# A change to a kernel

A Trainium2 kernel in raw Bass. Each change is traced through the code before it is run; then its result is given, and at the end why.

## The inputs

From the reference program:

~~~python
D_MODEL = 1024
BATCH = 1
SEQ = 256
DEPTH = 2
GRID_W = 64
CTX_LEN = 256
HEAD_DIM = 64
ATTN_SCALE = HEAD_DIM ** -0.5
BLOCK = 128
N_MIX_HEADS = D_MODEL // HEAD_DIM
A_HEADS = N_MIX_HEADS // 2
A_KV_HEADS = A_HEADS // 4
A_WINDOW = 128
B_HEADS = N_MIX_HEADS - A_HEADS
NA_KH_MAX = 8
NA_KW = 16
NA_QCOLS = 16
NA_KCOLS = 32
C_HEADS = D_MODEL // (2 * HEAD_DIM)
C_VDIM = 2 * HEAD_DIM
ROPE_THETA = 10000.0
ROPE_AXIS_DIM = HEAD_DIM // 2
FF_DIM = 256 * math.ceil(8 * D_MODEL / (3 * 256))
N_EXPERTS = 8
TOP_K = 2
EXPERT_FF = 7 * D_MODEL // 2
LN_EPS = 1e-5
N_EVEN = (DEPTH + 1) // 2
N_ODD = DEPTH // 2
DN_ALPHA = (2 * DEPTH) ** 0.25
DN_BETA = (8 * DEPTH) ** -0.25
MASK_VALUE = -1e30
A_Q = A_HEADS * HEAD_DIM
A_KV = A_KV_HEADS * HEAD_DIM
B_W = B_HEADS * HEAD_DIM
AB_SPLITS = [A_Q, A_Q + A_KV, A_Q + 2 * A_KV, A_Q + 2 * A_KV + B_W, A_Q + 2 * A_KV + 2 * B_W]
AB_IN = A_Q + 2 * A_KV + 3 * B_W
AB_OUT = A_Q + B_W
C_QK = C_HEADS * 2 * HEAD_DIM
~~~

The reference program's inputs, by name, type and shape:

~~~text
x: float32 [1, 256, 1024]
c: float32 [1, 1024]
ctx: float32 [1, 256, 1024]
c_ctx: float32 [1024]
w_mod: float32 [2, 1024, 6144]
b_mod: float32 [2, 6144]
ln_g: float32 [2, 2, 1024]
ln_b: float32 [2, 2, 1024]
w_in_ab: float32 [1, 1024, 2304]
w_out_ab: float32 [1, 1024, 1024]
sink_a: float32 [1, 8]
rpb_b: float32 [1, 8, 15, 31]
w_in_c: float32 [1, 1024, 3072]
w_out_c: float32 [1, 1024, 1024]
lam_c: float32 [1, 4, 64]
subln_c: float32 [1, 128]
w_ffn_up: float32 [1, 1024, 5632]
w_ffn_down: float32 [1, 2816, 1024]
w_router: float32 [1, 1024, 8]
w_exp_up: float32 [1, 8, 1024, 7168]
w_exp_down: float32 [1, 8, 3584, 1024]
~~~

## The kernel

This version passes the check below. Parts that the changes do not touch are left out, as marked.

~~~python
import math
from contextlib import ExitStack
import numpy as np
import concourse.bass as bass
from concourse import mybir
F32 = mybir.dt.float32
F32R = mybir.dt.float32r
U32 = mybir.dt.uint32
I32 = mybir.dt.int32
ALU = mybir.AluOpType
ACT = mybir.ActivationFunctionType
AX = mybir.AxisListType
P = 128
D = 1024
KT = D // P
SEQ = 256
CTX = 256
BLK = 4
TOK = BLK * P
DEPTH = 2
# ... lines 21 to 36 left out
EPS = 1e-5
ALPHA = (2 * DEPTH) ** 0.25
# ... lines 39 to 51 left out
C_ID, C_ROT, C_MA, C_MB, C_COS, C_SIN, C_IOTA, C_ADD = 0, 128, 256, 768, 832, 1088, 1344, 1352
C_ALL = 1354
NS = 3
# ... lines 55 to 83 left out
    half = HD // 2
# ... lines 85 to 116 left out
def trunk(nc, x, ctx_in, vecs, consts, item_consts, w_mod, ln_g, ln_b, w_in_ab, w_out_ab, sink_a, rpb, w_in_c,
          w_out_c, lam_c, subln, w_up, w_down, w_router, w_eup, w_edown, out):
    ctx = ExitStack()
    with ctx:
        base = 16512
        def sb(name, shape, dt, off):
            return nc.alloc_sbuf_tensor_at(name, shape, dt, offset=base + off)
        def sem(name):
            return ctx.enter_context(nc.semaphore(name))
        K = 1024
        X = sb("X", [P, BLK, D], F32, 0)
# ... lines 128 to 133 left out
        CN = sb("CN", [P, C_ALL], F32, 112 * K)
# ... lines 135 to 143 left out
        SM = sb("SM", [P, 384], F32, o); o += 1536
        IDX = sb("IDX", [P, 2, 8], U32, o); o += 64
        R0 = 125 * K
# ... lines 147 to 159 left out
        VR = sb("VR", [112, P], F32, R0 + 62 * K)
        VRN = sb("VRN", [48, P], F32, R0 + 62 * K + 512)
        ZP = sb("ZP", [B_HEADS * DR, ZL + 1], F32, R0 + 64 * K)
        GT = sb("GT", [P, FT, TOK], F32, R0)
        GH = sb("GH", [P, 2, 4, TOK], F32R, R0 + 44 * K)
        GL = sb("GL", [P, 2, 4, TOK], F32R, 16 * K)
        T = sb("T", [P, 2, 512], F32, R0 + 60 * K)
        GATE = sb("GATE", [P, 2, D], F32, R0 + 64 * K)
        LNR = sb("LNR", [P, 2, D], F32, R0 + 72 * K)
        TMP = sb("TMP", [P, 512], F32, R0 + 80 * K)
        WR = sb("WR", [P, KT, LANE], F32, 113 * K)
        LSUM = sb("LSUM", [P, SEQ], F32, R0 + 48 * K)
        NST = EFT // 4
        up_order = [(0, "g", 0), (0, "g", 1), (1, "g", 0), ("big", "g", 0),
                    (1, "g", 1), (2, "g", 0), (2, "g", 1), ("big", "g", 1),
# ... lines 175 to 181 stand in the diff
        big_at = [q for q, o in enumerate(order) if o[0] == "big"]
        small_at = [q for q, o in enumerate(order) if o[0] != "big"]
        assert CPI % MRING == 0 and len(big_at) == BPI and 2 * MOD_PRE % RING == 0
        FS = sb("FS", [P, KT, NS * LANE], F32, 0)
        SEL = sb("SEL", [P, 2, 640], F32, 3 * K)
        GA = sb("GA", [P, EFT, BIG], F32, 16 * K)
        HE = sb("HE", [P, KT, BIG], F32R, 44 * K)
        LE = sb("LE", [P, KT, BIG], F32R, 52 * K)
        FE = sb("FE", [P, KT, BIG], F32, 52 * K)
        TH = sb("TH", [P, 2, 4, BIG], F32R, 44 * K)
# ... lines 192 to 199 stand in the diff
        LNR3 = sb("LNR3", [P, 2, D], F32, 92 * K)
        GS = sb("GS", [P, NS, EFT, LANE], F32, R0 + 40 * K)
        o = R0 + 40 * K + 4 * NS * EFT * LANE
        MT = sb("MT", [P, 2, 512], F32, o); o += 4096
        AF = sb("AF", [P, 2, 512], F32, o); o += 4096
        TL = sb("TL", [P, 2, 4, BIG], F32R, o - 8192)
        SSIL = sb("SSIL", [P, NS, P], F32, o); o += 4 * NS * P
        assert o <= R0 + 60 * K
        CM = sb("CM", [P, CM_ALL], F32, R0 + 60 * K)
        o = R0 + 60 * K + 4 * CM_ALL + (-4 * CM_ALL) % 32
# ... lines 210 to 212 left out
        YA = sb("YA", [P, 2, 512], F32, o); o += 4096
        YS = sb("YS", [P, NS, 512], F32, o); o += 6144
        assert o <= R0 + 82624, o - R0
        o = 112 * K + 512 + 5 * 2 * P * 4
        ACC = [sb(f"ACC{i}", [P, 512], F32, at) for i, at in enumerate((108 * K, 110 * K, R0 + 82624, o))]
# ... lines 218 to 228 left out
        ST6 = SM[:, 96:144].rearrange("p (b s) -> p b s", b=4)
        MV = SM[:, 144:152].rearrange("p (b s) -> p b s", b=4)
        SV = SM[:, 152:156]
        SQ = SM[:, 156:160]
        RS = SM[:, 160:164]
# ... lines 234 to 247 left out
        PS = ctx.enter_context(nc.psum_tensor("PS", [P, 8, 512], F32))
# ... lines 249 to 263 left out
        for nh in range(2):
# ... lines 265 to 267 left out
        for st in range(FT // 2):
# ... lines 269 to 272 left out
        for nh, u, nk, k0 in units:
# ... lines 274 to 279 left out
        for nh in range(2):
# ... lines 281 to 283 left out
        for nh in range(2):
# ... lines 285 to 356 left out
        s_gate = sem("gate_rows_ready")
        s_lnr = sem("norm_rows_landed")
        s_lnr3 = sem("last_norm_rows_landed")
        s_yps = sem("sublayer_out_in_psum")
        s_yread = sem("sublayer_out_read")
        s_var = sem("variance_ready")
        s_std = sem("deviation_ready")
        s_rs = sem("norm_scale_ready")
        s_xh = sem("normalised_block")
        s_ln = sem("norm_block_done")
# ... lines 367 to 389 left out
        s_sel = sem("small_token_selection_ready")
        s_selb = sem("big_token_selection_ready")
# ... lines 392 to 400 left out
        s_bused = sem("big_chunk_used")
# ... lines 402 to 412 left out
        s_smul = sem("small_product_ready")
        s_y = sem("expert_out_copied")
        s_gtp = sem("return_matrix_in_psum")
        s_gtc = sem("return_matrix_ready")
# ... lines 417 to 422 stand in the diff
        s_dve = sem("vector_chain")
        groups = [[(b, g) for b in range(4) for g in range(4)], [(b, g) for b in (2, 3) for g in range(4)]]
        NG0 = len(groups[0])
        assert MOD_ATT <= NG0 - 3 and MOD_PRE + MOD_ATT + sum(MOD_DOWN) == DEPTH * NB_MOD
# ... lines 427 to 442 left out
        ln_before = [0, 4, 8, 10, 12]
# ... lines 444 to 540 left out
        def small_used(who, what, st, h, i):
            return s_sused, i * SPI + (SPI + small_at.index(order.index((who, what, st, h))) + 1)
# ... lines 543 to 546 left out
        def _(sp):
            sp.dma_start(VR[:, :], vecs[0:112, :]).then_inc(s_const, 16)
            sp.dma_start(VRN[:, :], vecs[112:160, :]).then_inc(s_const, 16)
            sp.dma_start(CN[:, :], consts).then_inc(s_const, 16)
            def load_mod(m):
                l, nb, kh = m // N_MOD, m // 2 % NB_MOD, m % 2
                sp.dma_start(raw("mod", m), w_mod[l, nb, kh]).then_inc(landed("mod", m)[0], 16)
            for c in range(2 * MOD_PRE):
                if c >= RING:
                    sp.wait_ge(s_modused, c - RING + 1)
                load_mod(c)
            order_of = {v: k for k, v in pos.items()}
            for what, c in loads:
                before, cb = order_of[pos[what, c] - RING]
                sp.wait_ge(s_lo if before == "weight" else s_modused, cb + 1)
                if what == "mod":
                    load_mod(c)
                else:
                    kind, src = chunks[c]
                    sp.dma_start(kview(kind, raw(what, c)), src).then_inc(landed(what, c)[0], 16)
            sp.wait_ge(s_lo, C_MOE)
            last_i = last_load(sp)
            def load_experts(i, phase):
# ... lines 570 to 572 left out
                for q, (who, what, st, h) in enumerate(order):
                    if (what == "d") != (phase == "down"):
                        continue
                    if q >= MRING or not isinstance(i, int):
                        sp.wait_ge(*chunk_used(q - MRING, i))
                    if what == "d":
                        src = w_edown[bass.ds(e[who], 1), h, st]
                    else:
                        src = w_eup[bass.ds(e[who], 1), int(what == "u"), st, h]
                    sp.dma_start(expert_raw(q), src.rearrange("e p n -> p (e n)")).then_inc(s_mland[q % MRING], 16)
            load_experts(0, "up")
            with sp.Fori(0, last_i) as i:
                load_experts(i, "down")
                load_experts(i + 1, "up")
            load_experts(last_i, "down")
# ... lines 588 to 597 stand in the diff
            gp.memset(ZERO[:, :], 0.0).then_inc(s_zero, 1)
            gp.memset(ST[:, :, 2:LANE], 0.0).then_inc(s_stz, 1)
            for b in range(2):
                gp.dma_start(X[:, b, :], ctx_in[0, b * P:(b + 1) * P, :]).then_inc(s_x, 16)
                gp.dma_start(X[:, 2 + b, :], x[0, b * P:(b + 1) * P, :]).then_inc(s_x, 16)
# ... lines 603 to 622 left out
            for p in range(3):
                if p % 2 == 0:
                    gp.wait_ge(s_otr, 16 if p == 0 else 20)
                else:
                    gp.wait_ge(s_ln, ln_before[p])
# ... lines 628 to 634 left out
            gp.wait_ge(s_sel, 1)
            for part in range(4):
                gp.memset(ACC[part][:, :], 0.0).then_inc(s_ini, 1)
        @block.tensor
        def _(pe):
            mm = nc.tensor.matmul
# ... lines 641 to 661 left out
            def mod_rows(n0, n1, bank):
# ... lines 663 to 669 left out
                mod_columns(n1 - 1, bank).then_inc(s_modcol, 1)
# ... lines 671 to 673 left out
            def h_phase(h):
# ... lines 675 to 678 left out
                else:
                    pe.wait_ge(s_ln, ln_before[h])
# ... lines 681 to 687 left out
            def h_halves(h):
                for half in range(2):
                    for j in range(2):
                        b = 2 * half + j
                        pe.wait_ge(s_xh, ln_before[h - 1] + b + 1)
                        if j == 0:
                            pe.wait_ge(s_yread, y_read[h - 1] + 4 + 2 * half + 2)
                        for dt in range(KT):
                            bank, at = half_place(half, dt)
# ... lines 697 to 700 left out
            def gates(p):
                l, seg = p // 2, 2 if p % 2 == 0 else 5
                for s, st in ((0, 1), (1, 0)) if l == 0 else ((1, 0),):
                    for half in range(2):
                        for j in range(4):
                            col = MODC[:, l, seg * 8 + half * 4 + j, st:st + 1].to_broadcast([P, P])
                            last = nc.tensor.transpose(PS[:, gate_bank(p, s, half), j * P:(j + 1) * P], col, ident)
                        last.then_inc(s_gps, 1)
# ... lines 709 to 893 left out
            def project_out(l):
# ... lines 895 to 898 left out
                for nh in range(2):
                    if nh == 1:
                        pe.wait_ge(s_gate, 4 if l == 0 else 10)
# ... lines 902 to 914 left out
            def ffn():
# ... lines 916 to 936 left out
                for i, (nh, u, nk, k0) in enumerate(units):
                    w = split_ready(c)
                    pe.wait_ge(s_gl, i + 1)
                    if i == DU:
                        pe.wait_ge(s_gate, 8)
# ... lines 942 to 956 left out
                    if 1 <= i <= MOD_DOWN[0]:
                        n = MOD_PRE + MOD_ATT + i - 1
                        pe.wait_ge(s_gate, 8)
# ... lines 960 to 977 left out
            def router():
                pe.wait_ge(s_wr, 16)
                for k in range(KT):
                    pe.wait_ge(s_hf, h_before[3] + k + 1)
                    lane = k % 4 * LANE
                    last = mm(PS[lane:lane + LANE, 4, 0:SEQ], WR[:, k, :], F[:, k, CTX:TOK],
                              start=(k < 4), stop=(k >= 4))
                last.then_inc(s_lp, 1)
                pe.wait_ge(s_cm, 16)
                pe.wait_ge(s_ll, 1)
                for b in range(2):
# ... lines 989 to 994 stand in the diff
                    mm(PS[0:NC, 3, 8:16], one[:, 0:NC], MASKS[:, b, :], start=(b == 0), stop=(b == 1))
                pe.wait_ge(s_rm, 2)
                for b in range(2):
                    last = mm(PS[0:NC, 3, 0:1], MASKP[:, b, :], one[:, 0:1], start=(b == 0), stop=(b == 1))
                last.then_inc(s_rk, 1)
                mm(PS[:, 2, 0:8], tri, MASKS[:, 0, :], start=True, stop=True)
                mm(PS[:, 2, 8:16], tri, MASKS[:, 1, :], start=True, stop=False)
                mm(PS[:, 2, 8:16], one, MASKS[:, 0, :], start=False, stop=True).then_inc(s_rk, 1)
                pe.wait_ge(s_pr, 1)
                mm(PS[0:NC, 3, 16:24], one[0:NC, 0:NC], CMPR, start=True, stop=True).then_inc(s_nd, 1)
                pe.wait_ge(s_pp, 1)
                mm(PS[0:NC, 3, 24:25], tri[0:NC, 0:NC], PRES, start=True, stop=True).then_inc(s_ix, 1)
                pe.wait_ge(s_isel, 1)
                n = (NS + 1) * NI
                mm(PS[0:1, 3, 32:32 + n], CM[0:NC, M_C:M_C + 1], CHOICE, start=True, stop=True)
                mm(PS[0:1, 3, 72:72 + n], CM[0:NC, M_E:M_E + 1], CHOICE, start=True, stop=True).then_inc(s_tb, 1)
# ... lines 1011 to 1016 left out
            def gather_big(dt):
                for b in range(2):
                    last = mm(PS[:, dt // 2, dt % 2 * BIG:(dt % 2 + 1) * BIG], X[:, 2 + b, dt * P:(dt + 1) * P],
# ... lines 1020 to 1022 left out
            def gather(i, dt):
                if dt >= 2:
                    pe.wait_ge(s_gev, i * KT + (dt - 1))
                for b in range(2):
                    last = mm(PS[:, 7 if dt % 2 == 0 else 1, 0:SLOTS], X[:, 2 + b, dt * P:(dt + 1) * P],
                              SEL[:, b, 0:SLOTS], start=(b == 0), stop=(b == 1))
                last.then_inc(s_gat, 1)
            def scatter(b, bank):
                for n in range(2 + NS):
# ... lines 1032 to 1040 stand in the diff
                for dt in range(KT):
                    gather_big(dt)
                def phases(i):
                    first = isinstance(i, int)
                    def big_up(st, what, kh):
# ... lines 1046 to 1050 left out
                        pe.wait_ge(s_blo, i * BPI + (BPI + a + 1))
# ... lines 1052 to 1058 left out
                        last.then_inc(s_bused, 1)
                    def small_up(st, j, what, kh):
                        n = 6 * st + 3 * (what == "u") + j
                        q = order.index((j, what, st, kh))
                        if kh == 0:
                            if n >= 2:
                                pe.wait_ge(s_sev, i * (6 * NST) + (n - 1))
                            elif not first:
                                pe.wait_ge(s_y, i * 10 + (6 + j))
# ... lines 1068 to 1074 left out
                    def small_turn(n):
                        pe.wait_ge(s_sev, i * (6 * NST) + (n + 1))
                        if n >= 2:
                            pe.wait_ge(s_sadd, i * (6 * NST) + (n - 1))
                        if n % 2 == 1:
                            if n == 7:
                                pe.wait_ge(s_bga, i * (2 * NST) + 2)
                            elif n in (9, 11, 15):
                                pe.wait_ge(s_gtc, i * 3 + {9: 1, 11: 2, 15: 3}[n])
                            elif n > 7 and n % 6 == 1:
                                pe.wait_ge(s_bga, i * (2 * NST) + n // 6 * 2)
                            elif n in (1, 3) and not first:
                                pe.wait_ge(s_myd, i * 4 + (-1 if n == 1 else 0))
                        for ht in range(4):
                            last = nc.tensor.transpose(PS[:, turn_bank(n), ht * P:(ht + 1) * P],
                                                       SST[:, n % 3, ht * P:(ht + 1) * P], ident)
                        last.then_inc(s_stp, 1)
                    def big_turn(st, s):
                        n = 2 * st + s
                        pe.wait_ge(s_bmul, i * (2 * NST) + (n + 1))
                        if s == 0:
                            pe.wait_ge(s_sadd, i * (6 * NST) + 6 * (st + 1))
                        elif st < NST - 1:
                            pe.wait_ge(s_bga, i * (2 * NST) + n)
                        for k in range(4):
                            last = nc.tensor.transpose(PS[:, big_turn_bank(st, s), k * P:(k + 1) * P], AF[:, s, k * P:(k + 1) * P], ident)
                        last.then_inc(s_btp, 1)
# ... lines 1102 to 1109 left out
                    def big_down(nh, st):
                        n = nh * NST + st
                        a = 4 * NST + n
                        pe.wait_ge(s_tl, i * (2 * NST) + (n + 1))
                        if n == 0:
                            pe.wait_ge(s_bsil, i * (2 * NST) + 2 * NST)
                        pe.wait_ge(s_blo, i * BPI + (BPI + a + 1))
                        wh, wl = kview("m", BH[:, a % 2, :]), kview("m", expert_low(big_at[a]))
                        for k in range(4):
                            for s in range(2):
                                sl = slice(s * P, (s + 1) * P)
                                last = mm3(PS[:, 2 * nh + s, :], TH[:, n % 2, k, sl], TL[:, n % 2, k, sl],
                                           wh[:, k, :], wl[:, k, :], st == 0 and k == 0, st == NST - 1 and k == 3)
                        last.then_inc(s_bused, 1)
                    def small_down(nh, st, j):
                        q = order.index((j, "d", st, nh))
                        if nh == 0:
                            pe.wait_ge(s_smul, i * (3 * NST) + (3 * st + j + 1))
                            if st == 0 and j < 2:
                                pe.wait_ge(s_sev, i * (6 * NST) + (6 * NST - 1 + j))
                            if st == 0 and j == 2:
                                pe.wait_ge(s_bga, i * (2 * NST) + 2 * NST - 1)
                        elif st == 0:
                            pe.wait_ge(s_y, i * 10 + 10 + (1, 2, 5)[j])
                        pe.wait_ge(*expert_landed(q, i))
                        w = kview("m", expert_raw(q))
                        for k in range(4):
                            last = mm(PS[k * LANE:(k + 1) * LANE, 4 + j, :], GS[:, j, st * 4 + k, :], w[:, k, :],
                                      start=(st == 0), stop=(st == NST - 1))
                        last.then_inc(s_sused, 1)
                    def up():
# ... lines 1141 to 1144 left out
                        for st in range(NST):
# ... lines 1146 to 1153 left out
                            if st == 0 and not first:
                                pe.wait_ge(s_y, i * 10 + 10)
# ... lines 1156 to 1168 left out
                            if st == 0 and not first:
                                pe.wait_ge(s_sadd, i * (6 * NST) + 2)
                                scatter(1, 6)
# ... lines 1172 to 1177 left out
                            small_turn(n + 3)
                            small_up(st, 1, "u", 1)
                            small_up(st, 2, "u", 0)
                            if st == 1:
                                back_turn(1)
                            small_up(st, 2, "u", 1)
# ... lines 1184 to 1217 stand in the diff
                with pe.Fori(0, last_i) as i:
# ... lines 1219 to 1229 stand in the diff
            project_out(0)
            h_halves(1)
            ffn()
            h_halves(2)
# ... lines 1234 to 1240 left out
        def _(act):
# ... lines 1242 to 1273 left out
            def project(l):
                t = 0 if l == 0 else NT0
                for c, tiles in projection(l):
                    split(c + 2)
                    for cols, dst in tiles:
# ... lines 1279 to 1285 left out
                        else:
                            fn(dst, PS[:, tile_bank(l, t), cols], ACT.Copy).then_inc(s_qdr, 1)
# ... lines 1288 to 1323 left out
            def attention1():
# ... lines 1325 to 1343 left out
                def root(q):
                    act.wait_ge(s_ssq, q + 1)
                    fn(SR2(q), SS(q), ACT.Sqrt).then_inc(s_ssr, 1)
# ... lines 1347 to 1368 left out
            def gates(p):
                n = (0, 4, 8, 10)[p]
                for s in ((0, 1) if p < 2 else (1,)):
                    for half in range(2):
                        act.wait_ge(s_gps, n + 1)
                        dst = GATE3 if p == 3 else GATE[:, s, :]
                        fn(dst[:, half * 512:(half + 1) * 512], PS[:, gate_bank(p, s, half), :], ACT.Copy)\
                            .then_inc(s_gate, 1)
                        n += 1
            def root_table():
                fn(SM[:, 247:248], CN[:, C_IOTA:C_IOTA + 1], ACT.Sqrt)
            def norm_halves(p):
# ... lines 1381 to 1383 left out
                def block(b):
                    act.wait_ge(s_var, 4 * p + b + 1)
                    fn(SQ[:, b:b + 1], SV[:, b:b + 1], ACT.Sqrt).then_inc(s_std, 1)
# ... lines 1387 to 1389 left out
                def modulate(half, dts):
                    for dt in dts:
                        act.wait_ge(s_hps, h_before[h] + half * KT + dt // 2 * 2 + 2)
                        bank, at = half_place(half, dt)
# ... lines 1394 to 1403 left out
            def norm(p):
                act.wait_ge(s_var, 6 + p + 1)
                n = len(ln_blocks(p))
                fn(SQ[:, 0:n], SV[:, 0:n], ACT.Sqrt).then_inc(s_std, 1)
                act.wait_ge(s_rs, 6 + p + 1)
                for i, b in enumerate(ln_blocks(p)):
                    fn(X[:, b, :], X[:, b, :], ACT.Identity, bias=NMR[:, i:i + 1], scale=RS[:, i:i + 1])\
                        .then_inc(s_xh, 1)
# ... lines 1412 to 1449 left out
            for i in range(len(units)):
                if i == 0:
                    gates(1)
# ... lines 1453 to 1460 left out
            root_table()
            norm_halves(1)
            mixer(1)
            h_phase(3)
            act.wait_ge(s_lp, 1)
# ... lines 1466 to 1471 stand in the diff
                ps = PS[:, 7 if dt % 2 == 0 else 1, 0:SLOTS]
                shift, scale = MODC[:, 1, 24 + dt, 0:1], MODC[:, 1, 32 + dt, 0:1]
                fn(FE[:, dt, :], ps[:, 0:BIG], ACT.Identity, bias=shift, scale=scale)
                fn(FS[:, dt, :], ps[:, BIG:SLOTS], ACT.Identity, bias=shift, scale=scale).then_inc(s_gev, 1)
            def gathered_hi(i, kh):
                act.wait_ge(s_gev, i * KT + 4 * (kh + 1))
                half = slice(4 * kh, 4 * kh + 4)
                fn(HE[:, half, :], FE[:, half, :], ACT.Copy).then_inc(s_heh, 1)
            def out_one(j, nh, i):
                if j == "big":
                    act.wait_ge(s_bused, i * BPI + (4 * NST + (nh + 1) * NST))
                    for s in range(2):
                        fn(YA[:, s, :], PS[:, 2 * nh + s, :], ACT.Copy).then_inc(s_y, 1)
                else:
                    act.wait_ge(*small_used(j, "d", NST - 1, nh, i))
                    fn(YS[:, j, :], PS[:, 4 + j, :], ACT.Copy).then_inc(s_y, 1)
# ... lines 1488 to 1500 left out
            last_i = last_load(act)
            def phases(i):
                def big_hi(a):
                    act.wait_ge(*expert_landed(big_at[a], i))
                    if a >= 2 or not isinstance(i, int):
                        act.wait_ge(s_bused, i * BPI + (a - 1))
                    fn(BH[:, a % 2, :], expert_raw(big_at[a]), ACT.Copy).then_inc(s_bhi, 1)
                def big_silu(st):
                    act.wait_ge(s_bused, i * BPI + (4 * st + 2))
# ... lines 1510 to 1517 left out
                def big_product_hi(n):
                    st = n % NST
                    act.wait_ge(s_bused, i * BPI + (4 * NST + max(n - 1, 0)))
# ... lines 1521 to 1523 left out
                def small_copy(st, at):
                    n = 6 * st + at
                    act.wait_ge(*small_used(at % 3, "gu"[at // 3], st, 1, i))
# ... lines 1527 to 1532 left out
                def back_copy(part):
                    act.wait_ge(s_gtp, i * 3 + (part + 1))
                    n = 2 if part < 2 else 1
                    fn(BACK[:, 2 * part:2 * part + n, :],
                       PS[:, 6, 0:n * 2 * P].rearrange("p (n q) -> p n q", n=n), ACT.Copy).then_inc(s_gtc, 1)
# ... lines 1538 to 1565 left out
                def down(more):
                    for nh in range(2):
                        for st in range(NST):
                            n = nh * NST + st
                            if (nh, st) == (1, 0):
                                out_one(0, 0, i)
                                out_one(1, 0, i)
                                out_one("big", 0, i)
                                out_one(2, 0, i)
                            if n + 1 < 2 * NST:
                                big_hi(4 * NST + n + 1)
                            if n == 0:
                                big_copy(NST - 1, 0)
# ... lines 1579 to 1608 stand in the diff
            done = [0]
            chain = [0]
            term = [0]
            chain_sem = [s_dve]
            def link(ins):
                ins.then_inc(chain_sem[0], 1)
                chain[0] += 1
                dve.wait_ge(chain_sem[0], term[0] + chain[0])
            def split(upto):
                for c in range(done[0], min(upto, C_MOE)):
                    dve.wait_ge(s_hi, c + 1)
                    n = width(c)
                    v.tensor_tensor(WL[:, c % 2, 0:n], raw("weight", c)[:, 0:n], WH[:, c % 2, 0:n].bitcast(F32),
                                    ALU.subtract).then_inc(s_lo, 1)
# ... lines 1623 to 1630 left out
            v.reduce_sum(LT[:, 0:2], prod, AX.X).then_inc(s_lam, 1)
# ... lines 1632 to 1637 left out
            def mod_columns(n0, n1, bank):
# ... lines 1639 to 1643 left out
                v.tensor_tensor(MODC[:, l, nb:ne, :], ps, VT[:, l * 48 + nb:l * 48 + ne].unsqueeze(2)
                                .to_broadcast([P, ne - nb, 2]), ALU.add).then_inc(s_modc, 1)
# ... lines 1646 to 1663 left out
            def h_halves(h):
                for half in range(2):
                    toks = slice(half * CTX, (half + 1) * CTX)
                    for k in range(0, KT, 2):
                        dve.wait_ge(s_hf, h_before[h] + half * KT + k + 2)
                        link(v.tensor_copy(HH[:, k:k + 2, toks], F[:, k:k + 2, toks]))
                        v.tensor_tensor(HL[:, k:k + 2, toks], F[:, k:k + 2, toks],
                                        HH[:, k:k + 2, toks].bitcast(F32), ALU.subtract).then_inc(s_hr, 1)
            def spread(p, b):
                xb = X[:, b, :]
# ... lines 1674 to 1676 left out
                v.tensor_tensor(xb, xb, LNR[:, 1, :], ALU.add).then_inc(s_ln, 1)
            def h_phase(h):
                toks = slice(0, TOK)
                for dt in range(KT):
                    dve.wait_ge(s_hf, h_before[h] + dt + 1)
                    link(v.tensor_copy(HH[:, dt, toks], F[:, dt, toks]))
                    v.tensor_tensor(HL[:, dt, toks], F[:, dt, toks], HH[:, dt, toks].bitcast(F32),
                                    ALU.subtract).then_inc(s_hr, 1)
            def rope(l, i):
                cos, sin = CN[:, C_COS:C_COS + SEQ], CN[:, C_SIN:C_SIN + SEQ]
                turned = OSB if l == 0 else OSBX
                for n, tt, j in rope_tiles(l, i):
# ... lines 1689 to 1694 left out
                    v.tensor_tensor(t, t, turned[:, 0:SEQ], ALU.add).then_inc(s_rope, 1)
            def attention0():
# ... lines 1697 to 1699 left out
                def front(gi, b, g):
                    nk = n_keys(0, b)
                    two = b >= 2
                    for j in range(4):
# ... lines 1704 to 1708 left out
                        if two:
                            add = CN[:, C_MA + (b - 2) * SEQ:C_MA + (b - 1) * SEQ] if g < 2 else \
# ... lines 1711 to 1731 left out
                    v.tensor_scalar(NM(gi), top, -1.0, None, ALU.mult).then_inc(s_nm, 1)
                def normalise(i):
# ... lines 1734 to 1738 left out
                    for pair in range(2):
# ... lines 1740 to 1744 left out
                        for j in (2 * pair, 2 * pair + 1):
                            v.tensor_scalar(S[:, i % 2, j, 0:nk], S[:, i % 2, j, 0:nk], RI(i)[:, j:j + 1], None,
                                            ALU.mult).then_inc(s_nrm, 1)
                def block_lo(i):
# ... lines 1749 to 1751 left out
                    v.tensor_tensor(HL[:, 2 * g:2 * g + 2, b * P:(b + 1) * P],
                                    PS[:, 4 + i % 2, 0:256].rearrange("p (j q) -> p j q", j=2),
                                    hd.bitcast(F32), ALU.subtract).then_inc(s_otr, 1)
# ... lines 1755 to 1770 left out
            def attention1():
# ... lines 1772 to 1791 left out
                def back(i):
# ... lines 1793 to 1795 left out
                    v.tensor_tensor(osb1(i // 4)[:, g * 256:(g + 1) * 256].rearrange("p (h d) -> p h d", h=2),
                                    PS[:, 4 + i % 2, 0:256].rearrange("p (h d) -> p h d", h=2),
                                    r[:, :, 0:1].to_broadcast([P, 2, P]), ALU.mult).then_inc(s_osb, 1)
# ... lines 1799 to 1834 left out
            def residual(p, nh):
                dve.wait_ge(s_gate, (4, 8, 10, 12)[p])
                for b in ln_blocks(p):
                    residual_block(p, nh, b)
            def residual_block(p, nh, b):
# ... lines 1840 to 1847 left out
                gate = GATE3[:, half] if p == 3 else GATE[:, b // 2, half]
                tmp = TMP3 if p == 3 else TMP
                link(v.tensor_tensor(tmp[:, :], y, gate, ALU.mult))
                v.scalar_tensor_tensor(X[:, b, half], X[:, b, half], ALPHA, tmp[:, :],
                                       ALU.mult, ALU.add).then_inc(s_yread, 1)
                dve.wait_ge(s_yread, y_read[p] + nh * len(bs) + i + 1)
                link(v.bn_stats(ST6[:, i, nh * 6:nh * 6 + 6], X[:, b, half]))
            def norm_halves(p):
                def variance(b):
                    link(v.bn_aggr(MV[:, b, :], ST6[:, b, :]))
                    v.tensor_scalar(SV[:, b:b + 1], MV[:, b, 1:2], EPS, None, ALU.add).then_inc(s_var, 1)
                def scale(b):
                    dve.wait_ge(s_std, 4 * p + b + 1)
# ... lines 1861 to 1870 left out
            def norm(p):
                bs = ln_blocks(p)
                for i, b in enumerate(bs):
                    link(v.bn_aggr(MV[:, i, :], ST6[:, i, :]))
                n = len(bs)
                v.tensor_scalar(SV[:, 0:n], MV[:, 0:n, 1], EPS, None, ALU.add).then_inc(s_var, 1)
                dve.wait_ge(s_std, 6 + p + 1)
                link(v.reciprocal(RS[:, 0:n], SQ[:, 0:n]))
                v.scalar_tensor_tensor(NMR[:, 0:n], MV[:, 0:n, 0], -1.0, RS[:, 0:n], ALU.mult, ALU.mult)\
                    .then_inc(s_rs, 1)
                dve.wait_ge(*((s_lnr3, 32) if p == 3 else (s_lnr, 32 * (p + 1))))
                for i, b in enumerate(bs):
                    xb = X[:, b, :]
                    dve.wait_ge(s_xh, ln_before[p] + i + 1)
                    rows = LNR3 if p == 3 else LNR
                    link(v.tensor_tensor(xb, xb, rows[:, 0, :], ALU.mult))
                    v.tensor_tensor(xb, xb, rows[:, 1, :], ALU.add).then_inc(s_ln, 1)
# ... lines 1888 to 1912 left out
            def product_lo(i):
# ... lines 1914 to 1917 left out
                v.tensor_tensor(down_lo(i)[:, 0:nk, :], GT[:, k0:k0 + nk, :], down_hi(i)[:, 0:nk, :].bitcast(F32),
                                ALU.subtract).then_inc(s_gl, 1)
            split(2)
            mixer(0)
            for st in range(FT // 2):
                cg = C_UP + 2 * st
                split(cg + 3)
                for j in range(2):
# ... lines 1926 to 1929 left out
                    v.tensor_tensor(GT[:, 2 * st + j, :], T[:, j, :], PS[:, st % 2 * 4 + 2 + j, :],
                                    ALU.mult).then_inc(s_mul, 1)
# ... lines 1932 to 1937 left out
            for i in range(len(units)):
# ... lines 1939 to 1944 left out
                if i == DU:
                    dve.wait_ge(s_ln, 4)
# ... lines 1947 to 1952 left out
            v.memset(SM[:, 244:245], 0.0).then_inc(s_blo, BPI)
            v.memset(SM[:, 245:246], 0.0).then_inc(s_y, 10)
            v.memset(SM[:, 246:247], 0.0).then_inc(s_sused, SPI)
# ... lines 1956 to 1965 left out
            v.tensor_tensor(MASKS, OH[:, :, 0, :], OH[:, :, 1, :], ALU.add).then_inc(s_rm, 1)
# ... lines 1967 to 1969 left out
            v.tensor_tensor(DIF, M8[:, :, 1], M8[:, :, 0], ALU.subtract).then_inc(s_gx, 1)
# ... lines 1971 to 1977 left out
            v.tensor_scalar(CMPR, CM[0:NC, M_NI:M_NI + NE], RANK, PRES0, ALU.is_le, ALU.mult).then_inc(s_pr, 1)
# ... lines 1979 to 1988 left out
            v.tensor_scalar(PRES, RANK, NIT, PRES0, ALU.is_ge, ALU.mult).then_inc(s_pp, 1)
# ... lines 1990 to 1995 left out
            v.tensor_scalar(CHOICE[:, 0:NS * NI], CM[0:NC, M_SLOT:M_SLOT + NS * NI], IDXC, PRES,
                            ALU.is_equal, ALU.mult).then_inc(s_isel, 1)
# ... lines 1998 to 2005 left out
            def select(i, ready=None):
# ... lines 2007 to 2014 left out
                last.then_inc(s_sel, 1)
# ... lines 2016 to 2018 left out
                last.then_inc(s_selb, 1)
            def select_weighted(i):
                c, e = slot_loads(i, TC, NC), slot_loads(i, TE, NE - 1)
                dve.wait_ge(s_gat, i * KT + KT)
                for b in range(2):
                    v.tensor_scalar(SEL[:, b, 0:BIG], CM[:, M_IOTA:M_IOTA + BIG], POS[:, b, bass.ds(c[3], 1)],
                                    GW[:, b, bass.ds(e[3], 1)], ALU.is_equal, ALU.mult)
                    for j in range(NS):
                        last = v.tensor_scalar(SEL[:, b, BIG + j * P:BIG + (j + 1) * P], CM[:, M_I32:M_I32 + P],
                                               POS[:, b, bass.ds(c[j], 1)], GW[:, b, bass.ds(e[j], 1)],
                                               ALU.is_equal, ALU.mult)
                last.then_inc(s_selg, 1)
            def gathered_lo(i, kh):
                dve.wait_ge(s_heh, i * 2 + (kh + 1))
                half = slice(4 * kh, 4 * kh + 4)
                v.tensor_tensor(LE[:, half, :], FE[:, half, :], HE[:, half, :].bitcast(F32),
                                ALU.subtract).then_inc(s_he, 1)
# ... lines 2036 to 2041 stand in the diff
            link(v.tensor_scalar(SUD, EXD, 1.0, None, ALU.add))
            link(v.reciprocal(WTOP[:, :, 0], SUD))
            link(v.tensor_tensor(WTOP[:, :, 1], EXD, WTOP[:, :, 0], ALU.mult))
            link(v.tensor_tensor(OHW, OH, WTOP.unsqueeze(3).to_broadcast([P, 2, 2, NE]), ALU.mult))
            link(v.tensor_tensor(GW, OHW[:, :, 0, :], OHW[:, :, 1, :], ALU.add))
# ... lines 2047 to 2049 left out
            last_i = last_load(dve)
            def phases(i):
                first = isinstance(i, int)
                def big_lo(a):
                    dve.wait_ge(s_bhi, i * BPI + (a + 1))
                    v.tensor_tensor(expert_low(big_at[a]), expert_raw(big_at[a]), BH[:, a % 2, :].bitcast(F32),
                                    ALU.subtract).then_inc(s_blo, 1)
                def big_product(st):
                    dve.wait_ge(s_bused, i * BPI + (4 * st + 4))
                    for s in range(2):
# ... lines 2060 to 2062 left out
                        v.tensor_tensor(AF[:, s, :], MT[:, s, :], PS[:, 2 + s, :], ALU.mult).then_inc(s_bmul, 1)
                def big_product_lo(n):
# ... lines 2065 to 2070 left out
                    v.tensor_tensor(TL[:, n % 2, :, :], GA[:, 4 * st:4 * st + 4, :], TH[:, n % 2, :, :].bitcast(F32),
                                    ALU.subtract).then_inc(s_tl, 1)
# ... lines 2073 to 2080 left out
                def small_product(st, j):
# ... lines 2082 to 2085 left out
                    v.tensor_tensor(gs, gs, SSIL[:, j, :].rearrange("p (k t) -> p k t", k=4),
                                    ALU.mult).then_inc(s_smul, 1)
# ... lines 2088 to 2111 left out
                def down(more):
                    for nh in range(2):
                        for st in range(NST):
# ... lines 2115 to 2117 left out
                                big_product_lo(n + 1)
                            if (nh, st) == (1, 0) and more:
                                select(i + 1, i * 3 + 3)
                            if (nh, st) == (1, 1):
# ... lines 2122 to 2127 stand in the diff
                        gathered_lo(i + 1, 1)
                return up, down, big_lo
            phases(0)[0]()
# ... lines 2131 to 2144 stand in the diff
    w = w.transpose(axes)
    return np.ascontiguousarray(w).reshape(*w.shape[:-2], CW)
def kernel(**inputs):
    import concourse.bacc as bacc
# ... lines 2149 to 2168 left out
~~~

## The check

Each version is built for the chip and then run in the instruction-level simulator with its race detector on. The run must end, and the outputs must be finite and agree with the reference within bounds. A version can fail by a data race, a semaphore race, a deadlock, NaN or inf, wrong values, a read of memory that it has not written, or a refusal by the build. The simulator fills memory that was never written with NaN and refuses most reads of bytes that still belong to an earlier tile. The race detector takes semaphore waits and drains, with what follows from them, as order. Queue order serves between TensorE's matmuls and transposes, except in the row-tile case below; on another engine it does not order a compute instruction's write after an earlier compute instruction's read, whatever the distance. It also counts as data races, when nothing orders them, two engines on one PSUM bank and 32-partition quadrant, reads included; two matmuls from different row tiles of one tiling mode into one bank and quadrant; and two Pool instructions in which different Q7 cores both read or both write the same 16 partitions, the cores being counted from each operand's start partition. A wait on an engine's compute instruction covers its earlier compute instructions. Most reads of SBUF or PSUM bytes last written under another tensor's name are refused, padding included.

## Change 1, to the kernel above

~~~diff
--- before.py
+++ after.py
@@ -175,7 +175,9 @@
                     (0, "u", 0), (0, "u", 1), (1, "u", 0), ("big", "u", 0),
                     (1, "u", 1), (2, "u", 0), (2, "u", 1), ("big", "u", 1)]
         order = [(who, what, st, kh) for st in range(NST) for who, what, kh in up_order]
-        order += [(who, "d", st, nh) for nh in range(2) for st in range(NST) for who in (0, 1, "big", 2)]
+        order += [(who, "d", st, 0) for st in range(NST) for who in (0, 1, "big", 2)]
+        order += [(who, "d", st, 1) for st in range(NST) for who in (0, "big", 1)]
+        order += [(2, "d", st, 1) for st in range(NST)]
         CPI = len(order)
         BPI = 6 * NST
         SPI = CPI - BPI
@@ -192,8 +194,8 @@
         BH = sb("BH", [P, 2, CW], F32R, 60 * K)
         RAWA = sb("RAWA", [P, 4, CW], F32, 76 * K)
         RAWAL = sb("RAWAL", [P, 4, CW], F32R, 76 * K)
-        GATE3 = sb("GATE3", [P, D], F32, 16 * K)
-        TMP3 = sb("TMP3", [P, 512], F32, 20 * K)
+        GATE3 = sb("GATE3", [P, D], F32, R0 + 32 * K)
+        TMP3 = sb("TMP3", [P, 512], F32, R0 + 36 * K)
         BACK = sb("BACK", [P, 5, 2 * P], F32, 112 * K + 512)
         RAWB = sb("RAWB", [P, MRING - 4, CW], F32, R0)
         RAWBL = sb("RAWBL", [P, MRING - 4, CW], F32R, R0)
@@ -417,6 +419,8 @@
         s_sc2 = sem("scattered_in_psum")
         s_myd = sem("expert_out_added")
         s_dve2 = sem("vector_chain_after_experts")
+        s_yg = sem("expert_out_gated")
+        s_fin = sem("output_half_ready")
         s_out = sem("output_stored")
         s_lam = sem("lambda_exp_input")
         s_lame = sem("lambda_exp_done")
@@ -588,10 +592,11 @@
             sp.wait_ge(*chunk_used(2 - MRING, last_i + 1))
             sp.dma_start(LNR3[:, 0, :], ln_g[1, 1].partition_broadcast(P)).then_inc(s_lnr3, 16)
             sp.dma_start(LNR3[:, 1, :], ln_b[1, 1].partition_broadcast(P)).then_inc(s_lnr3, 16)
-            for b in (2, 3):
-                sp.wait_ge(s_ln, ln_before[3] + b - 1)
-                sp.dma_start(out[0, (b - 2) * P:(b - 1) * P, :], X[:, b, :]).then_inc(s_out, 16)
-            sp.wait_ge(s_out, 32)
+            for n, (b, half) in enumerate(((2, 0), (2, 1), (3, 0), (3, 1))):
+                cols = slice(half * 512, (half + 1) * 512)
+                sp.wait_ge(s_fin, n + 1)
+                sp.dma_start(out[0, (b - 2) * P:(b - 1) * P, cols], X[:, b, cols]).then_inc(s_out, 16)
+            sp.wait_ge(s_out, 64)
         @block.gpsimd
         def _(gp):
             gp.memset(ZP[:, :], 0.0).then_inc(s_zp, 1)
@@ -989,6 +994,7 @@
                     last = mm(PS[:, 5, b * NE:(b + 1) * NE], LSUM[:, b * P:(b + 1) * P], CM[:, M_SUM:M_SUM + NE],
                               start=True, stop=True)
                 last.then_inc(s_lg, 1)
+                gates(3)
                 tri, one = CM[:, M_TRI:M_TRI + P], CM[:, M_ONE:M_ONE + P]
                 pe.wait_ge(s_rm, 1)
                 for b in range(2):
@@ -1032,9 +1038,17 @@
                     y = YA[:, n, :] if n < 2 else YS[:, n - 2, :]
                     last = mm(PS[:, bank, :], BACK[:, n, b * P:(b + 1) * P], y, start=(n == 0), stop=(n == 1 + NS))
                 last.then_inc(s_sc2, 1)
+            def scatter_last(sources):
+                for bank, b in ((7, 0), (1, 1)):
+                    for n in sources:
+                        y = YA[:, n, :] if n < 2 else YS[:, n - 2, :]
+                        last = mm(PS[:, bank, :], BACK[:, n, b * P:(b + 1) * P], y, start=(n == 0), stop=(n == 1 + NS))
+                    if sources[-1] == 1 + NS:
+                        last.then_inc(s_sc2, 1)
             def experts():
                 pe.wait_ge(s_tab, 1)
                 pe.wait_ge(s_sel, 1)
+                pe.wait_ge(s_gate, 12)
                 for dt in range(KT):
                     gather_small(dt)
                 pe.wait_ge(s_selb, 1)
@@ -1184,34 +1198,45 @@
                             big_up(st, "u", 1)
                             small_turn(n + 4)
                     def down(more):
-                        for nh in range(2):
-                            for st in range(NST):
-                                small_down(nh, st, 0)
-                                if (nh, st) == (1, 6) and more:
-                                    gather(i + 1, 7)
-                                small_down(nh, st, 1)
-                                if (nh, st) == (0, 0):
-                                    small_turn(6 * NST - 1)
-                                big_down(nh, st)
-                                if (nh, st) == (0, 0):
-                                    big_turn(NST - 1, 0)
-                                    big_turn(NST - 1, 1)
-                                if (nh, st) == (1, 1):
-                                    pe.wait_ge(s_gtc, i * 3 + 3)
-                                    pe.wait_ge(s_y, i * 10 + 15)
-                                    scatter(0, 7)
-                                if (nh, st) == (1, 2):
-                                    scatter(1, 0)
-                                if nh == 1 and 3 <= st < 6 and more:
-                                    if st == 3:
-                                        pe.wait_ge(s_sel, i + 2)
-                                        pe.wait_ge(s_selb, i + 2)
-                                        pe.wait_ge(s_myd, i * 4 + 2)
-                                    gather(i + 1, 2 * (st - 3))
-                                    gather(i + 1, 2 * (st - 3) + 1)
-                                small_down(nh, st, 2)
-                                if (nh, st) == (1, 5) and more:
-                                    gather(i + 1, 6)
+                        for st in range(NST):
+                            small_down(0, st, 0)
+                            small_down(0, st, 1)
+                            if st == 0:
+                                small_turn(6 * NST - 1)
+                            big_down(0, st)
+                            if st == 0:
+                                big_turn(NST - 1, 0)
+                                big_turn(NST - 1, 1)
+                            small_down(0, st, 2)
+                        for st in range(NST):
+                            small_down(1, st, 0)
+                            small_down(1, st, 1)
+                            big_down(1, st)
+                            if st == 1:
+                                pe.wait_ge(s_gtc, i * 3 + 3)
+                                pe.wait_ge(s_y, i * 10 + 15)
+                                scatter(0, 7)
+                            if st == 2:
+                                scatter(1, 0)
+                        for st in range(NST):
+                            small_down(1, st, 2)
+                            if more and st < 4:
+                                if st == 0:
+                                    pe.wait_ge(s_sel, i + 2)
+                                    pe.wait_ge(s_selb, i + 2)
+                                    pe.wait_ge(s_myd, i * 4 + 2)
+                                gather(i + 1, 2 * st)
+                                gather(i + 1, 2 * st + 1)
+                            if not more and st == 3:
+                                pe.wait_ge(s_myd, i * 4 + 1)
+                                pe.wait_ge(s_yg, 2)
+                                scatter_last((0, 1))
+                            if not more and st == 5:
+                                pe.wait_ge(s_yg, 4)
+                                scatter_last((2, 3))
+                        if not more:
+                            pe.wait_ge(s_yg, 5)
+                            scatter_last((4,))
                     return up, down
                 last_i = last_load(pe)
                 phases(0)[0]()
@@ -1219,11 +1244,6 @@
                     phases(i)[1](True)
                     phases(i + 1)[0]()
                 phases(last_i)[1](False)
-                pe.wait_ge(s_y, last_i * 10 + 20)
-                gates(3)
-                pe.wait_ge(s_gate, 12)
-                scatter(0, 6)
-                scatter(1, 7)
             h_phase(0)
             project(0)
             attention0()
@@ -1466,6 +1486,7 @@
             fn(LSUM[:, :], PS[:, 4, 0:SEQ], ACT.Copy).then_inc(s_ll, 1)
             act.wait_ge(s_gx, 1)
             fn(EXD, DIF, ACT.Exp).then_inc(s_ge, 1)
+            gates(3)
             act.wait_ge(*used[C_MOE - 1])
             def gathered(i, dt):
                 act.wait_ge(s_gat, i * KT + (dt + 1))
@@ -1579,30 +1600,27 @@
                                 big_copy(NST - 1, 1)
                             if n + 1 < 2 * NST:
                                 big_product_hi(n + 1)
-                            if nh == 1 and 3 <= st < 6 and more:
-                                gathered(i + 1, 2 * (st - 3))
-                                gathered(i + 1, 2 * (st - 3) + 1)
-                            if (nh, st) == (1, 5) and more:
-                                gathered(i + 1, 6)
-                                gathered(i + 1, 7)
+                    if not more:
+                        root_table()
+                        return
                     out_one(0, 1, i)
                     out_one(1, 1, i)
-                    if more:
-                        act.wait_ge(s_bused, i * BPI + (BPI - 1))
-                        gathered_hi(i + 1, 0)
-                        phases(i + 1)[2](0)
-                        act.wait_ge(s_bused, i * BPI + BPI)
-                        gathered_hi(i + 1, 1)
                     out_one("big", 1, i)
+                    for dt in range(KT):
+                        gathered(i + 1, dt)
+                    for kh in range(2):
+                        gathered_hi(i + 1, kh)
                     out_one(2, 1, i)
+                    phases(i + 1)[2](0)
                 return up, down, big_hi
             phases(0)[0]()
             with act.Fori(0, last_i) as i:
                 phases(i)[1](True)
                 phases(i + 1)[0]()
             phases(last_i)[1](False)
-            gates(3)
-            norm(3)
+            for n in range(2):
+                act.wait_ge(s_var, 10 + n)
+                fn(SQ[:, n:n + 1], SV[:, n:n + 1], ACT.Sqrt).then_inc(s_std, 1)
         @block.vector
         def _(dve):
             v = nc.vector
@@ -2036,6 +2054,40 @@
             def add_back(part, bank, count):
                 dve.wait_ge(s_sc2, count)
                 v.tensor_tensor(ACC[part][:, :], ACC[part][:, :], PS[:, bank, :], ALU.add).then_inc(s_myd, 1)
+            def blend(n, nh):
+                b, half = 2 + n, slice(nh * 512, (nh + 1) * 512)
+                if (n, nh) == (0, 0):
+                    dve.wait_ge(s_myd, last_i * 4 + 4 - 2)
+                    dve.wait_ge(s_gate, 12)
+                link(v.tensor_tensor(TMP3[:, :], ACC[2 * n + nh][:, :], GATE3[:, half], ALU.mult))
+                link(v.scalar_tensor_tensor(X[:, b, half], X[:, b, half], ALPHA, TMP3[:, :], ALU.mult, ALU.add))
+                if nh == 0:
+                    link(v.bn_stats(ST6[:, n, 0:6], X[:, b, half]))
+            def last_sums(i):
+                gate = GATE3[:, 512:1024]
+                dve.wait_ge(s_bused, i * BPI + 2 * BPI)
+                for s in range(2):
+                    v.tensor_tensor(YA[:, s, :], PS[:, 2 + s, :], gate, ALU.mult).then_inc(s_yg, 1)
+                for j in range(NS):
+                    dve.wait_ge(*small_used(j, "d", NST - 1, 1, i))
+                    v.tensor_tensor(YS[:, j, :], PS[:, 4 + j, :], gate, ALU.mult).then_inc(s_yg, 1)
+                for n in range(2):
+                    half = X[:, 2 + n, 512:1024]
+                    dve.wait_ge(s_sc2, i * 4 + 3 + n)
+                    link(v.tensor_tensor(half, half, PS[:, (7, 1)[n], :], ALU.add))
+                    link(v.bn_stats(ST6[:, n, 6:12], half))
+                    link(v.bn_aggr(MV[:, n, :], ST6[:, n, :]))
+                    v.tensor_scalar(SV[:, n:n + 1], MV[:, n, 1:2], EPS, None, ALU.add).then_inc(s_var, 1)
+                dve.wait_ge(s_lnr3, 32)
+                for n in range(2):
+                    xb = X[:, 2 + n, :]
+                    link(v.scalar_tensor_tensor(xb, xb, MV[:, n, 0:1], LNR3[:, 0, :], ALU.subtract, ALU.mult))
+                    dve.wait_ge(s_std, 10 + n)
+                    link(v.reciprocal(RS[:, n:n + 1], SQ[:, n:n + 1]))
+                    for h in range(2):
+                        cols = slice(h * 512, (h + 1) * 512)
+                        v.scalar_tensor_tensor(X[:, 2 + n, cols], X[:, 2 + n, cols], RS[:, n:n + 1], LNR3[:, 1, cols],
+                                               ALU.mult, ALU.add).then_inc(s_fin, 1)
             dve.wait_ge(s_tab, 1)
             select(0)
             dve.wait_ge(s_ge, 1)
@@ -2122,6 +2174,11 @@
                                 add_back(0, 7, i * 4 + 1)
                             if (nh, st) == (1, 2):
                                 add_back(2, 0, i * 4 + 2)
+                            if not more and nh == 1 and 3 <= st:
+                                blend(*((0, 0), (1, 0), (0, 1), (1, 1))[st - 3])
+                    if not more:
+                        last_sums(i)
+                        return
                     if more:
                         gathered_lo(i + 1, 0)
                         phases(i + 1)[2](0)
@@ -2131,14 +2188,8 @@
             with dve.Fori(0, last_i) as i:
                 phases(i)[1](True)
                 phases(i + 1)[0]()
+            chain_sem[0], chain[0], term[0] = s_dve2, 0, 0
             phases(last_i)[1](False)
-            chain_sem[0], chain[0], term[0] = s_dve2, 0, 0
-            add_back(1, 6, last_i * 4 + 3)
-            add_back(3, 7, last_i * 4 + 4)
-            dve.wait_ge(s_myd, last_i * 4 + 4)
-            residual(3, 0)
-            residual(3, 1)
-            norm(3)
 INPUTS = ["x", "ctx", "vecs", "consts", "item_consts", "w_mod", "ln_g", "ln_b", "w_in_ab", "w_out_ab", "sink_a", "rpb_b",
           "w_in_c", "w_out_c", "lam_c", "subln_c", "w_ffn_up", "w_ffn_down", "w_router", "w_exp_up", "w_exp_down"]
 def in_chunks(w, axes):
~~~

### Trace

1. The diff, hunk by hunk.
- `order`: down chunks for nh=1 become (0, big, 1) per st, then seven chunks of small 2.
- `GATE3`, `TMP3` move from 16K/20K to R0+32K/R0+36K.
- New semaphores `s_yg`, `s_fin`.
- SP stores four half blocks on `s_fin`, then waits `s_out` 64.
- PE router gains `gates(3)`; `scatter_last` is added (banks 7, 1); `experts` waits `s_gate` 12; `down` is rewritten; the tail with `s_y`, `gates(3)` and two scatters goes.
- ACT: `gates(3)` follows EXD; `down` returns early when not `more`; copies and gathers move; the tail becomes two Sqrt on `s_var` 10 and 11.
- DVE: `blend` and `last_sums` are added; `down` calls them; `chain_sem` switches earlier; the old tail goes.

2. Counts. EXPERT_FF = 3584, so EFT = 28 and NST = 7. Up chunks are 7·16 = 112. Down chunks are 7·4 + 7·3 + 7 = 56, the same as before. CPI = 168, BPI = 42 (28 up, 14 down), SPI = 126. `big_at` still has 42 entries and big down chunks stay in (nh, st) order, so index a = 28+n still fits. PE runs nh=1 as small 0, small 1, big, while the order is 0, big, 1. Does that disturb a counter? `small_used` counts small chunks only, in the order 0, 1, and big has its own counter. The ring needs chunk landings only, and SP waits for the chunk one ring back, so the swap is harmless.

3. Space for the moved rows. `RAWA` holds four chunks from 76K, ending where `ACC0` starts at 108K, which fits CW = 2048 and 8 KiB a chunk. `RAWB` starts at R0 with MRING-4 chunks, and `GS` begins at R0+40K. Since 168 % MRING must be 0, five chunks (MRING 9) is excluded; four chunks end at R0+32K. GATE3 takes R0+32K to R0+36K and TMP3 R0+36K to R0+38K, both below `GS`. `GT` covered these bytes, but its readers belong to the first layer's FFN, long before EXD. Layer 1 names in lines 147-159 are not printed, so overlap with them cannot be settled.

4. The early `gates(3)`. PE raises `s_gps` from 10 to 12 and ACT waits n+1 = 11, 12, raising `s_gate` to 12. Is there a cycle through ACT's `s_gx` wait? PE issues the gates just after `s_lg`, without waiting for ACT, and DVE reaches `s_gx` after `s_lg`. No cycle appears. `gate_bank` is not printed, so its banks beside the router's banks 2, 3, 4 and 5 cannot be compared. PE waits `s_gate` 12 before the first gather, which orders ACT's read before the gathers write.

5. A middle item, `more` true. PE finishes all `big_down(1, st)` and then starts small 2 with gathers. Gather dt=2 waits `s_gev` (i+1)·8+1, from ACT's `gathered(i+1, 0)`. ACT gets there after `out_one(0,1)`, `out_one(1,1)` and `out_one("big",1)`, whose last chunks PE has already issued. Then `gathered_hi` and `out_one(2,1)` follow. `big_hi(0)` for the next item needs its load: q=3 waits for the chunk one ring back, a small-2 chunk already used by then. No circular wait is found. Bank 1 for gathers held big nh=0, s=1, copied before `s_y` 15, which PE awaited.

6. The last item, ACT. It skips the nh=1 `out_one` calls, so `s_y` stops five short. The removed PE wait on `last_i * 10 + 20` was its reader, and `scatter_last` uses `s_yg` instead. `s_var` counts: two `norm_halves` give 8, `norm(2)` gives 9, and the new ones 10 and 11, matching `6 + 2 + 1` and the Sqrt waits.

7. The last item, DVE. `blend` (0,0) waits `s_myd` last_i·4+2, satisfied by its own two `add_back` calls, and `s_gate` 12. ACC parts 1 and 3 hold only earlier items' sums, and the last item's nh=1 part comes through `scatter_last`. The multiplication of YA by the gate before the scatter is linear, so the algebra agrees. YA is overwritten after `s_myd`, which follows `s_sc2` and hence PE's reads. SBUF/PSUM operands there are one PSUM input each, legal for VectorE.

8. The first wait of `last_sums`: `dve.wait_ge(s_bused, i * BPI + 2 * BPI)`. Which value can `s_bused` reach? PE raises it once per big chunk: 28 in up, 14 in down, 42 per item. After item i that is (i+1)·42 if it starts at 0. Does it carry a preload of BPI, like `s_blo`? The printed preloads are `s_blo` by BPI, `s_y` by 10 and `s_sused` by SPI. Test a preload against the other waits: `big_silu` waits i·42+4st+2, that is 2 for item 0 st 0, exactly after both g chunks; `big_product` waits i·42+4st+4; `out_one("big", nh)` waits i·42+28+7(nh+1), 35 and 42. With a preload of 42 these would all be open before any matmul and ACT and DVE would read unfinished banks. `big_hi` for a=0 waits i·42-1, the count at which the previous item's a=40 is used, also with no preload. So `s_bused` starts at zero.

9. Numbers. With last_i = 1 the wait asks 126 and the final count is 84. With last_i = 2 it asks 84+84 = 168 and the final count is 126. The formula fits the offset of `s_blo`, not of `s_bused`. Can later work supply 42 more? PE after `big_down(1, 6)` of the last item issues only small 2 and scatters; nothing raises `s_bused`.

10. The consequence. DVE never issues the `s_yg` increments. PE at small 2, st 3 waits `s_yg` 2 and stops; ACT waits `s_var` 10; SP waits `s_fin` 1. Each stays blocked on every schedule and for every last_i.

11. The remaining places: `s_sc2` at i·4+3 and +4 matches two scatters plus two `scatter_last` increments. `LNR3` at 92K is RAWA slot 2, and SP waits on chunk index CPI+2-MRING, slot 2's last user. These close.

12. Weighing. The unseen gate bank and layer 1 overlays leave a possible race, but the printed lines show none. The `s_bused` count falls short of the threshold by exactly 42 on every schedule. The forecast is a hang in the last item's tail, with DVE the root of it.

Verdict before the run: it deadlocks (chance of passing: 3 in 100).

### Result

The version read memory that it had not written, or went out of bounds.

~~~text
RuntimeError: Attempt to read data for sbuf tensor CN_56 (id: 13) accessed memory that's potentially conflicting with
  - BACK_102 (line 123, 
~~~

## Trying a fix

The message names a read of `CN` that meets bytes of `BACK`; the rest is cut. `CN` starts at 112K and spans 1354 · 4 = 5416 bytes. `BACK` starts at 112K + 512 and spans 5120, so it takes `CN` from column 128 on. Change 1 calls `root_table()` in the last item's `down`, and that reads column `C_IOTA` = 1344, byte 5376, after `back_copy` wrote `BACK`. Earlier calls precede `BACK`. The dummy Sqrt needs any live non-negative operand. Column `C_ID` = 0 lies in the 512 bytes left free, likely kept for `ident`, so the call can stay. Separately, trace steps 8 to 10 hold: `last_sums` asks `s_bused` for i · 42 + 84, while the count ends at i · 42 + 42. That wait must lose one `BPI`.

~~~diff
--- before.py
+++ after.py
@@ -1397,5 +1397,5 @@
                         n += 1
             def root_table():
-                fn(SM[:, 247:248], CN[:, C_IOTA:C_IOTA + 1], ACT.Sqrt)
+                fn(SM[:, 247:248], CN[:, C_ID:C_ID + 1], ACT.Sqrt)
             def norm_halves(p):
                 h = p + 1
@@ -2066,5 +2066,5 @@
             def last_sums(i):
                 gate = GATE3[:, 512:1024]
-                dve.wait_ge(s_bused, i * BPI + 2 * BPI)
+                dve.wait_ge(s_bused, i * BPI + BPI)
                 for s in range(2):
                     v.tensor_tensor(YA[:, s, :], PS[:, 2 + s, :], gate, ALU.mult).then_inc(s_yg, 1)
~~~

Column 0 of `CN` ends below `BACK`, so the dummy Sqrt reads bytes still owned by `CN`. The `s_bused` wait then asks exactly the final count, which PE reaches with `big_down(1, 6)`, and `s_yg`, `s_var` and `s_fin` can follow. The counts of `s_sc2`, `s_var` and `s_std` agree. What remains open is the unprinted `gate_bank` beside the router's banks, and whether left-out lines of `down` set `term` again after the earlier reset. Chance of passing: 68 in 100.

The patched version passed the check.

The pass confirms the two lines together. That the old `s_bused` wait would hang rests on the counts, since no run tested either line alone. The patch removes the refused read, lowers the `s_bused` threshold by one `BPI`, keeps the early `root_table()` and adds no wait. By the printed lines its first line only satisfies the check, since the result of that Sqrt is thrown away; its second line removes the hang. Changing the helper covers its earlier calls too. That `ident` is why the first 512 bytes stay free was marked as likely, a guess at left-out lines. The patched version was not run on a chip.

## Why change 1 failed

The deciding rule is the check's: most reads of bytes last written under another tensor's name are refused, even if the value is thrown away. What protected the helper before was its place: the printed call stands before `norm_halves(1)`, when the experts have not begun and `back_copy` has written nothing.

On a chip this read only does harm if its value matters. It goes to `SM[:, 247:248]`, which no printed line reads, and the call serves to bring in the Sqrt table. By the printed code only the checker objects to it. The same version also carries a real hang, which the second repaired line removes.

The trace in hindsight. Step 6 is incomplete. It followed ACT's early return and semaphore counts but never opened the added `root_table()`; step 1 recorded only that `down` "returns early". The helper's body is printed with its source operand, and the declarations of `CN` and `BACK` show the overlap.

Steps 8 to 10 hold by the printed counts. The patched version waits on `i * BPI + BPI` and lacks this fault. The hang itself was not seen in a run, because the refused read came first: ACT reaches `root_table()` without needing anything that `last_sums` signals. Step 12's forecast of the outcome was wrong: it ranked the hang first without comparing it with what ACT executes on the way to its own wait.

To carry over. When a change calls an existing helper at a later phase, open its body and compute the byte range of each operand against tensors written since its earlier call, even if its result is thrown away. Keep tracing each engine up to its blocked wait before ranking a hang first.
